# A change to a kernel

A Trainium2 kernel in Tile. Each change is traced through the code before it is run; then its result is given, and at the end why.

## The inputs

From the reference program:

~~~python
D_MODEL = 1024
BATCH = 1
SEQ = 512
DEPTH = 2
CONV_WIDTH = 31
RET_HEADS = 4
RET_QK_DIM = D_MODEL
RET_V_DIM = 2 * D_MODEL
RET_HEAD_QK = RET_QK_DIM // RET_HEADS
RET_HEAD_V = RET_V_DIM // RET_HEADS
RET_CHUNK = 128
ROPE_BASE = 10000.0
FFN_DIM = 2816
FFN_CONV_WIDTH = 3
N_MIXERS = 2
N_CONV_LAYERS = (DEPTH + 1) // 2
N_RET_LAYERS = DEPTH // 2
EPS = 1e-6
kernel_name = "hybrid_conformer_conv_retnet_convffn"
_drawn_inputs = setup_inputs
def setup_inputs(seed: int = 0) -> dict:
    key = jax.random.key(seed)
    ks = jax.random.split(key, 20)
    D, F = D_MODEL, FFN_DIM
    na, nb = N_CONV_LAYERS, N_RET_LAYERS
    def nrm(k, shape, scale):
        return jax.random.normal(k, shape, dtype=jnp.float32) * scale
    ret_in = 2 * RET_QK_DIM + 2 * RET_V_DIM
    return {
        "x": nrm(ks[0], (BATCH, SEQ, D), 1.0),
        "positions": jnp.broadcast_to(jnp.arange(SEQ, dtype=jnp.int32)[None, :], (BATCH, SEQ)),
        "conv_w_in": nrm(ks[1], (na, D, 2 * D), D ** -0.5),
        "conv_dw_w": nrm(ks[2], (na, CONV_WIDTH, D), CONV_WIDTH ** -0.5),
        "conv_dw_b": nrm(ks[3], (na, D), 0.01),
        "conv_ln_g": 1.0 + nrm(ks[4], (na, D), 0.01),
        "conv_ln_b": nrm(ks[5], (na, D), 0.01),
        "conv_w_out": nrm(ks[6], (na, D, D), D ** -0.5),
        "ret_w_in": nrm(ks[7], (nb, D, ret_in), D ** -0.5),
        "ret_gn_g": 1.0 + nrm(ks[8], (nb, RET_V_DIM), 0.01),
        "ret_w_out": nrm(ks[9], (nb, RET_V_DIM, D), RET_V_DIM ** -0.5),
        "ffn_w_in": nrm(ks[10], (DEPTH, D, 2 * F), D ** -0.5),
        "ffn_dw_w": nrm(ks[11], (DEPTH, FFN_CONV_WIDTH, F), FFN_CONV_WIDTH ** -0.5),
        "ffn_dw_b": nrm(ks[12], (DEPTH, F), 0.01),
        "ffn_w_out": nrm(ks[13], (DEPTH, F, D), F ** -0.5),
        "norm_mix_g": 1.0 + nrm(ks[14], (DEPTH, D), 0.01),
        "norm_ffn_g": 1.0 + nrm(ks[15], (DEPTH, D), 0.01),
        "final_g": 1.0 + nrm(ks[16], (D,), 0.01),
    }
def setup_inputs(seed=0):
    import zlib
    import numpy as np
    out = dict(_drawn_inputs(seed))
    spreads = {}
    factors = {'conv_dw_b': 3.586,
     'conv_ln_g': 6.156,
     'conv_ln_b': 6.655,
     'ret_gn_g': 8.0,
     'ffn_dw_b': 7.971,
     'norm_mix_g': 4.522,
     'norm_ffn_g': 5.243,
     'final_g': 5.711}
    for name, (base, spread) in spreads.items():
        noise = np.random.default_rng([zlib.crc32(name.encode()), seed]).standard_normal(out[name].shape)
        drawn = base * np.exp(spread * noise) if base else spread * noise
        out[name] = __import__('jax').numpy.asarray(drawn.astype(out[name].dtype))
    for name, factor in factors.items():
        out[name] = (out[name] * factor).astype(out[name].dtype)
    return out
~~~

## The kernel

This version passes the check below. Parts that the changes do not touch are left out, as marked.

~~~python
from contextlib import ExitStack, nullcontext
import numpy as np
import concourse.bass as bass
import concourse.tile as tile
from concourse import mybir
from concourse._compat import with_exitstack
F32 = mybir.dt.float32
F32R = mybir.dt.float32r
I32 = mybir.dt.int32
AF = mybir.ActivationFunctionType
ALU = mybir.AluOpType
PSUM = bass.MemoryType.PSUM
P = 128
D = 1024
S = 512
KD = D // P
NTB = S // P
CW = 31
H = 4
DK = 256
DV = 512
F = 2816
NF = F // P
EPS = 1e-6
GROUPS = [[(0, 8, False), (8, 14, True), (14, 22, True)], [(0, 6, False), (6, 12, True), (12, 18, True), (18, 22, True)]]
N_WARM = 12
ON_PE = (3, 4, 6, 7)
PHASED = (6, 7)
N_PL = 10
SEQ = ("m0 m1 m2 b3 b4 t0 m3 t1 m4 t2 m5 p3 b6 m6 t5 p4 b7 s m7 c0 c1 c2 p6 c3 c4 c5 c6 h p7 qa e7a w5 ua qb e7b")
SEQ_OUT = {0: "va", 6: "ub vb"}
ON_DVE = 3
SHIFT = (0, 1)
PH = 4
WIDE = 64
ACC = (0, 1, 2, 3, 4, 5, 6)
HALF = {"": (0, S), "a": (0, S // 2), "b": (S // 2, S)}
PAD = CW - 1
NSH = 9
GC = P // PH
NM = NSH * PH * GC
COLS = {"mg": 16, "fg": 16, "dwb": 8, "lng": 8, "lnb": 8, "taps": CW * KD, "dwp": PH * len(PHASED), "fw0": 4 * NF, "fw1": 4 * NF}
N_COLS = sum(COLS.values())
N_CONV = 12
def _out_chunks(f0, f1, small_first):
    n = f1 - f0
    first = n % 4 if small_first and n % 4 else min(4, n)
    sizes = [first] + [4] * ((n - first) // 4) + ([(n - first) % 4] if (n - first) % 4 else [])
    return [(sum(sizes[:i]), m) for i, m in enumerate(sizes)]
def _chunks():
    out, blocks, pairs = [], [], []
    def cols(w, l, r0, nk, *ranges, apart=False):
        out.append((w, l, r0, nk, ranges, apart))
    for c in range(2):
        cols("conv_w_in", 0, 0, 8, (c * P, P), (D + c * P, P))
    for c in range(1, 4):
        cols("conv_w_in", 0, 0, 8, (D + 256 * c, 256))
        cols("conv_w_in", 0, 0, 8, (256 * c, 256))
    for g in range(2):
        for kc in range(2):
            cols("conv_w_out", 0, 512 * kc, 4, (512 * g, 512))
    def ffn(l):
        for f0, f1, by_blocks in GROUPS[l]:
            for f in range(f0, f1, 2):
                if by_blocks:
                    pairs.append(len(out))
                    for kc in range(2):
                        cols("ffn_w_in", l, 512 * kc, 4, (f * P, 256), (F + f * P, 256), apart=True)
                else:
                    cols("ffn_w_in", l, 0, 8, (f * P, 256))
                    cols("ffn_w_in", l, 0, 8, (F + f * P, 256))
            for g in range(2):
                for k0, kn in _out_chunks(f0, f1, l == 1 and f1 == NF and g == 1):
                    cols("ffn_w_out", l, (f0 + k0) * P, kn, (512 * g, 512))
    def qk(h):
        for part in range(2):
            cols("ret_w_in", 0, 0, 8, (D * part + DK * h, DK))
    def vg(h, part):
        for kc in range(2):
            cols("ret_w_in", 0, 512 * kc, 4, (2 * D + 2 * D * part + DV * h, DV))
    def vg_blocks(h):
        blocks.append(len(out))
        for kc, part in ((0, 0), (0, 1), (1, 1), (1, 0)):
            cols("ret_w_in", 0, 512 * kc, 4, (2 * D + 2 * D * part + DV * h, DV))
    def ro(h, groups=(0, 1)):
        for g in groups:
            cols("ret_w_out", 0, DV * h, 4, (512 * g, 512))
    ffn(0)
    qk(0)
    vg(0, 0)
    vg(0, 1)
    for h in range(1, H):
# ... lines 93 to 99 left out
LINE = 256
MAGIC = 12582912.0
TWO_PI = float(np.float32(6.283185))
def inv_two_pi_parts():
    v = 0x28BE60DB9391054A7F09D5F47D4D377036D8A5664F10E4107F9458EAF7AEF158
    parts, shift = [], 256
    for i in range(4):
        w = (v >> (shift - 18 - 16 * i)) & (0x3FFFF if i == 0 else 0xFFFF)
        parts.append(float(w) * 2.0 ** (-18 - 16 * i))
    return parts
@with_exitstack
def trunk(ctx, tc, xt_d, positions, ret_gn_g, final_g, weights_d, cols_d, mats_d, ident_d, decay_d, invf_d, out):
    nc = tc.nc
    pe, act, dve, pool = nc.tensor, nc.scalar, nc.vector, nc.gpsimd
    cp = ctx.enter_context(tc.tile_pool(name="cp", bufs=1))
    wp = ctx.enter_context(tc.tile_pool(name="wp", bufs=1))
    xp = ctx.enter_context(tc.tile_pool(name="xp", bufs=1))
    sp = ctx.enter_context(tc.tile_pool(name="sp", bufs=4))
    pp = ctx.enter_context(tc.tile_pool(name="pp", bufs=8, space=PSUM))
    xp8 = ctx.enter_context(tc.tile_pool(name="xp8", bufs=8))
    conv_scope = ExitStack()
    sp.tile([P, 3 * LINE // 16], F32, tag="pad", bufs=1, name="pad")
    cv = conv_scope.enter_context(tc.tile_pool(name="cv", reuse_waits="tile", bufs=2))
    def psum(name):
        return pp.tile([P, S], F32, tag="ps", name=name)
    def keep_warm(n):
        ps = psum(f"warm{len(warm)}")
        warm.append(ps)
        for _ in range(n):
            pe.matmul(ps[:, :P], ones, ones, start=True, stop=True)
    warm = []
    def pe_in_order():
        return tc.issue_after(next(i for i in reversed(nc.cur_bb.bb.instructions) if i.engine == mybir.EngineType.PE))
# ... lines 133 to 144 left out
    def load_weights(i, ends=None):
        nk, ncol = descs[i]
        raw = wp.tile([P, 2048], F32, tag="wr", bufs=4, name=f"wr{i}")
        raws[i] = raw
        ends = ends or [nk * ncol]
        for o, e in zip([0] + ends, ends):
            with tc.issue_after(behind[i]) if i in behind else nullcontext():
                latest[2] = nc.sync.dma_start(raw[:, o:e], weights_d[i, :, o:e])
            yield
    def split_weights(i, ends=None, unit=None):
        if i not in raws:
            next(load_weights(i))
        yield from split_raw(raws.pop(i), i, i if unit is None else unit, ends)
    def split_raw(raw, i, unit, ends=None):
# ... lines 159 to 161 left out
        def at(k, c0, c1):
            o = (k % per) * ncol
            return his[k // per][:, o + c0:o + c1], los[k // per][:, o + c0:o + c1]
        for s in range(0, nk * ncol, 1024):
            hi = wp.tile([P, 1024], F32R, tag="wh", bufs=4, name=f"wh{unit}_{s}")
            lo = wp.tile([P, 1024], F32R, tag="wl", bufs=4, name=f"wl{unit}_{s}")
# ... lines 168 to 180 left out
    FACTORS = ((0, None), (0, 1), (0, 2), (3, None), (1, 2), (0, 3), (2, None))
    def emit_weights(unit):
        i, n = units[unit]
        if i in pairs:
            for _ in split_raw(pair_factor(i, n), i, unit):
                pass
            return
        if n is None:
            for _ in split_weights(i, unit=unit):
                pass
            return
        if n == 0:
            for j in range(4):
                next(load_weights(i + j))
        to, add = FACTORS[n]
# ... lines 196 to 203 left out
        for _ in split_raw(raw, i, unit):
            pass
    sum_pool = [None]
    def prepare_pair(i):
        for j in (i, i + 1):
            next(load_weights(j))
        w = raws[i, "sum"] = sum_pool[0].tile([P, 1024], F32, tag="ws", bufs=1, name=f"ws{i}")
        dve.tensor_tensor(out=w, in0=raws[i][:, :1024], in1=raws[i][:, 1024:], op=ALU.add)
        pool.dma_start(raws[i][:, 1024:], weights_d[i + 1, :, 1024:], accum_op=ALU.add)
    def pair_factor(i, n):
        for j in (i, i + 2) if n == 3 else (i,):
            if j in pairs and j not in raws:
                prepare_pair(j)
        w11, w12, w = raws[i][:, :1024], raws[i][:, 1024:], raws[i, "sum"]
        w21, w22 = raws[i + 1][:, :1024], raws[i + 1][:, 1024:]
        if n == 1:
            pool.dma_start(w11, w12, accum_op=ALU.add)
        if n == 2:
            pool.dma_start(w21, w11, accum_op=ALU.add)
        return (w11, w21, w, w11, w12, w21, w22)[n]
    def weights_ahead(n):
        while state["emitted"] < min(state["used"] + n, len(units)):
            emit_weights(state["emitted"])
            state["emitted"] += 1
    def weights(ahead=1):
        i = state["used"]
        weights_ahead(1 + ahead)
        state["used"] += 1
        return ready.pop(i)
    def mm3(ps, wh, wl, xh, xl, first, last, **check):
        pe.matmul(ps, wh, xh, start=first, stop=False, **check)
        pe.matmul(ps, wl, xh, start=False, stop=False, **check)
        pe.matmul(ps, wh, xl, start=False, stop=last, **check)
    def mm3_all(pss, ws, xh, xl, first, last):
        for ps, (wh, wl) in zip(pss, ws):
            pe.matmul(ps, wh, xh, start=first, stop=False)
        for ps, (wh, wl) in zip(pss, ws):
            pe.matmul(ps, wl, xh, start=False, stop=False)
        for ps, (wh, wl) in zip(pss, ws):
            pe.matmul(ps, wh, xl, start=False, stop=last)
    ones = cp.tile([P, P], F32, name="ones")
    pool.memset(ones, 1.0)
    keep_warm(N_WARM)
    minus_half = cp.tile([P, NTB], F32, name="minus_half")
    pool.memset(minus_half, -0.5)
    ident = cp.tile([P, P], F32, name="ident")
    prm = cp.tile([P, N_COLS], F32, name="prm")
# ... lines 251 to 257 left out
    N_FIRST = COLS["mg"]
    by_phase = cp.tile([P, PH, WIDE // PH], F32, name="by_phase")
# ... lines 260 to 262 left out
    xs_all = cp.tile([P, KD, S], F32, name="xT")
    xT = [xs_all[:, k, :] for k in range(KD)]
    def rsqrt_small(v, n, name):
        p = v.shape[0]
        y = sp.tile([P, 8], F32, tag="rq_y", name=name + "y")[:p, :n]
        pool.tensor_tensor(out=y, in0=v, in1=minus_half[:p, :n], op=ALU.pow)
        return y
    class Rstd:
        def __init__(self, name):
            self.name = name
        def stats(self, acc):
            name = self.name
            ps = psum(name + "s")
            for tb in range(NTB):
                pe.transpose(ps[:, tb * P:(tb + 1) * P], acc[:, tb * P:(tb + 1) * P], ident)
            v = sp.tile([P, NTB], F32, tag="rs_v", name=name + "v")
            dve.tensor_reduce(out=v, in_=ps.rearrange("p (t f) -> p t f", f=P), axis=mybir.AxisListType.X, op=ALU.add)
            dve.tensor_scalar(out=v, in0=v, scalar1=1.0 / D, scalar2=EPS, op0=ALU.mult, op1=ALU.add)
            self.r = rsqrt_small(v, NTB, name)
        def bcast(self, eng=dve):
            name = self.name
            dg = xp.tile([P, NTB, P], F32, tag="nsq", bufs=2, name=name + "d")
            self.diag = eng.tensor_tensor(out=dg, in0=ident[:, None, :].to_broadcast([P, NTB, P]),
                                          in1=self.r[:, :, None].to_broadcast([P, NTB, P]), op=ALU.mult).ins
            pb = psum(name + "b")
            pe.matmul(pb, ones, dg.rearrange("p t f -> p (t f)"), start=True, stop=True)
            self.rb = xp.tile([P, S], F32, tag="rbc", bufs=2, name=name + "r")
            act.copy(self.rb, pb)
    def split(src, name, tags, hp, gain=None):
        hi = hp.tile([P, S], F32R, tag=tags[0], name=name + "h")
        lo = hp.tile([P, S], F32R, tag=tags[1], name=name + "l")
        if gain is None:
            to_hi, to_lo = (t.rearrange("p (a n) -> p a n", n=src.shape[2]) if len(src.shape) > 2 else t for t in (hi, lo))
            latest[0] = act.copy(to_hi, src)
            latest[1] = dve.tensor_tensor(out=to_lo, in0=src, in1=to_hi.bitcast(F32), op=ALU.subtract)
        else:
            latest[0] = act.activation(hi, src, AF.Copy, scale=gain)
            latest[1] = dve.scalar_tensor_tensor(out=lo, in0=src, scalar=gain, in1=hi.bitcast(F32), op0=ALU.mult, op1=ALU.subtract)
        return hi, lo
    class Norm(Rstd):
        def __init__(self, gain, name):
            super().__init__(name)
            self.gain, self.xs = gain, []
            self.acc = xp.tile([P, S], F32, tag="nacc", bufs=1, name=name + "acc")
        def split(self, k):
            self.xs.append(split(xT[k], f"{self.name}x{k}", ("xh", "xl"), xp8, self.gain[:, k:k + 1]))
        def square(self, k):
            square_into(self.acc, xT[k], k, self.name)
        def add(self, k):
            self.split(k)
            self.square(k)
        def stats(self):
            super().stats(self.acc)
    def square_into(acc, src, k, name):
        if k == 0:
            act.activation(acc, src, AF.Square)
        else:
            sq = xp.tile([P, S], F32, tag="nsq", bufs=2, name=f"{name}sq{k}")
            act.activation(sq, src, AF.Square)
            (pool if k < KD - 1 else dve).tensor_tensor(out=acc, in0=acc, in1=sq, op=ALU.add)
    QB = 32
    def blocks(t):
        return t.rearrange("p (a b q) -> p a b q", a=NTB, q=QB)
    def by_quarter(t):
        return t.rearrange("p (b a q) -> p a b q", a=NTB, q=QB)
    def quarters(dst, src, *engs):
        for p in range(P // QB):
            for c in range(P // QB):
                engs[c % len(engs)].dma_start(dst[c * QB:(c + 1) * QB, :, p, :], src[p * QB:(p + 1) * QB, c, :, :])
# ... lines 332 to 364 left out
    cos = cp.tile([P, S], F32, name="cos")
    sin = cp.tile([P, S], F32, name="sin")
    def rotary_tables(rp):
        homes = [("rbc", 2, xp), ("nacc", 1, xp), ("nsq", 2, xp), ("nsq", 2, xp), ("r0", 1, rp), ("r1", 1, rp)]
        prod, near, turn, *c = (p_.tile([P, S], F32, tag=tag, bufs=n, name=f"rot{j}") for j, (tag, n, p_) in enumerate(homes))
        posi, ang = prod.bitcast(I32), near
        invf = cp.tile([P, 1], F32, name="invf")
        with tc.issue_after(latest[0].ins):
            act.dma_start(posi, positions.partition_broadcast(P))
            act.dma_start(invf, invf_d)
        pool.tensor_copy(ang, posi)
        pool.tensor_scalar(out=ang, in0=ang, scalar1=invf, scalar2=None, op0=ALU.mult)
        q = inv_two_pi_parts()
        def turns(dst, src):
            dve.tensor_scalar(out=near, in0=src, scalar1=MAGIC, scalar2=-MAGIC, op0=ALU.add, op1=ALU.add)
            return dve.tensor_tensor(out=dst, in0=src, in1=near, op=ALU.subtract)
        yield
        with tc.issue_after(latest[1].ins):
            for j in range(2):
                dve.tensor_scalar(out=c[j].bitcast(I32), in0=ang.bitcast(I32), scalar1=-65536, scalar2=None,
                                  op0=ALU.bitwise_and)
                dve.tensor_tensor(out=c[2] if j else ang, in0=ang, in1=c[j], op=ALU.subtract)
        yield
        terms = [(j, i) for j, parts in ((0, 4), (1, 3), (2, 3)) for i in reversed(range(parts))]
        for m, (j, i) in enumerate(terms):
            with tc.issue_after(latest[1].ins):
                dve.tensor_scalar(out=prod, in0=c[j], scalar1=q[i], scalar2=None, op0=ALU.mult)
                if (i, j) == (0, 0):
                    turns(prod, prod)
                turns(prod if m else turn, prod)
                if m:
                    dve.tensor_tensor(out=turn, in0=turn, in1=prod, op=ALU.add)
            yield
        with tc.issue_after(latest[1].ins):
            turns(turn, turn)
            dve.tensor_scalar(out=prod, in0=turn, scalar1=0.25, scalar2=None, op0=ALU.add)
            turns(prod, prod)
        act.activation(sin, turn, AF.Sin, scale=TWO_PI)
        act.activation(cos, prod, AF.Sin, scale=TWO_PI)
    ss0 = sp.tile([P, 1], F32, tag="ss0", bufs=1, name="ss0")
    with conv_scope:
# ... lines 406 to 423 left out
        for k in range(KD):
# ... lines 425 to 431 left out
            for j in range(k - 3, k - 1 if k < KD - 1 else KD):
                sq = late if j == 0 else xp.tile([P, S], F32, tag="rbc" if j > 5 else "nsq", bufs=2, name=f"n0sq{j}")
# ... lines 434 to 440 left out
        for k in range(KD):
            for i in range(2):
                with pe_in_order():
                    mm3_all(first[2 * i:2 * i + 2], [ws[i](k, j * P, (j + 1) * P) for j in range(2)], *x0[k], k == 0,
                            k == KD - 1)
                hook = {(6, 0): n0.stats, (7, 0): n0.bcast}.get((k, i))
                if hook:
                    with pe_in_order():
# ... lines 449 to 451 left out
        def tap(t, k):
            r = t * KD + k
            return at_col["taps"][:, r:r + 1]
        cs, hps, pls = {}, {}, {}
        sh4 = cv.tile([P, P], F32, tag="sh4", bufs=1, name="sh4")
        shift = cv.tile([P, S], F32, tag="shift", bufs=1, name="shift")
        def conv_mm(i, half, which, w, o):
            t0, t1 = HALF[half]
            ps = psum(f"c{which}{i}{half}")[:, :t1 - t0]
            for k in range(KD):
                xh, xl = x0[k]
                mm3(ps, *w(k, o, o + P), xh[:, t0:t1], xl[:, t0:t1], k == 0, k == KD - 1)
            return ps
        mats, phs, gate, gates, taps_end = {}, {}, [None, None], [0], [None]
        def conv_mats(i, _):
            m = cv.tile([P, PH, NM], F32, tag="cmat", bufs=2, name=f"cmat{i}")
            with tc.issue_after(latest[2].ins):
                nc.sync.dma_start(m, mats_d[ON_PE.index(i)])
            mats[i] = [m[:, g].rearrange("p (s q) -> p s q", s=NSH) for g in range(PH)]
        def conv_gated(out, i, half, pg, pa):
            rb = n0.rb
            g = cv.tile([P, S], F32, tag="cgr", bufs=3, name=f"cgr{i}{half}")
            dve.tensor_tensor(out=g, in0=pg, in1=rb, op=ALU.mult)
            act.activation(g, g, AF.Sigmoid)
            g_ins = pool.tensor_tensor(out=g, in0=g, in1=rb, op=ALU.mult).ins
            if i == KD - 1:
                gate.append(g_ins)
            gates[0] += half != "b"
            if len(out.shape) > 2:
                pa, g = (t.rearrange("c (a p) -> c a p", p=PH) for t in (pa, g))
            gate[1] = dve.tensor_tensor(out=out, in0=pa, in1=g, op=ALU.mult).ins
        def conv_phases_in(i, half, pg, pa):
            a0, a1 = (t // PH for t in HALF[half])
            hq = cv.tile([P, PH, P], F32, tag="hq", bufs=2, name=f"hq{i}{half}")
            if i not in phs:
                phs[i] = cv.tile([P, PH, NSH - 1 + P], F32, tag="ph", bufs=2, name=f"ph{i}")
                pool.memset(phs[i][:, :, :NSH - 1], 0.0)
            ph = phs[i]
            conv_gated(hq[:, :, a0:a1].rearrange("c p a -> c a p"), i, half, pg, pa)
            for p in range(PH):
                nc.sync.dma_start(ph[p * GC:(p + 1) * GC, :, NSH - 1 + a0:NSH - 1 + a1], hq[:, p, a0:a1])
        def conv_phases(i, _):
# ... lines 494 to 499 left out
            if i in PHASED:
                yd = cv.tile([P, PH, P], F32, tag="hq", bufs=2, name=f"yd{i}")
                cs[i] = cv.tile([P, PH, P], F32, tag="cs", bufs=8, name=f"cs{i}")
# ... lines 503 to 509 left out
            else:
                cs[i] = cv.tile([P, S], F32, tag="cs", bufs=8, name=f"cs{i}")
                src = cv.tile([P, PH, P], F32, tag="hq", bufs=2, name=f"yb{i}")
                dst = cv.tile([P, PH, P], F32, tag="cgr", bufs=3, name=f"cq{i}")
# ... lines 514 to 520 left out
        def conv_glu(i, half, pg, pa):
            hp = cv.tile([P, PAD + S], F32, tag="hp", bufs=3, name=f"hp{i}")
            pool.memset(hp[:, :PAD], 0.0)
            conv_gated(hp[:, PAD:], i, half, pg, pa)
            hps[i] = hp
        def conv_pool_taps(i):
            hp = hps[i]
            pl = cv.tile([P, S], F32, tag="pla", bufs=2, name=f"pla{i}")
            pls[i] = pl
            for t in range(N_PL):
                if t == 0:
                    act.activation(pl, hp[:, t:t + S], AF.Identity, scale=tap(t, i), bias=dwb[:, i:i + 1])
                else:
                    tm = cv.tile([P, S], F32, tag="plt", bufs=2, name=f"plt{i}_{t}")
                    act.activation(tm, hp[:, t:t + S], AF.Copy, scale=tap(t, i))
                    gate[0] = pool.tensor_tensor(out=pl, in0=pl, in1=tm, op=ALU.add).ins
        def conv_dve_taps(i):
            hp = hps[i]
            a = psum(f"tp{i}")
            for t in range(N_PL, CW):
                if t == N_PL:
                    dve.tensor_scalar(out=a, in0=hp[:, t:t + S], scalar1=tap(t, i), scalar2=None, op0=ALU.mult)
                else:
                    dve.scalar_tensor_tensor(out=a, in0=hp[:, t:t + S], scalar=tap(t, i), in1=a, op0=ALU.mult, op1=ALU.add)
            c = cv.tile([P, S], F32, tag="cs", bufs=8, name=f"cs{i}")
            taps_end[0] = dve.tensor_tensor(out=c, in0=a, in1=pls[i], op=ALU.add).ins
            cs[i] = c
        def step_s(*_):
            ps = psum("cshift")
            for n, i in enumerate(SHIFT):
                pe.matmul(ps, ones, cs[i], start=n == 0, stop=n == len(SHIFT) - 1)
            act.activation(shift, ps, AF.Copy, scale=1.0 / (len(SHIFT) * P))
            for q in range(PH):
                c = slice(q * GC, (q + 1) * GC)
                act.activation(sh4[c], ps[c].rearrange("p (a q) -> p q a", q=PH)[:, q], AF.Copy,
                               scale=1.0 / (len(SHIFT) * P))
        def step_w(n, _):
            ps = psum(f"warm{len(warm)}")
            warm.append(ps)
            h = x0[KD - 1][0]
            for _ in range(n):
                pe.matmul(ps, h[:, :P], h, start=True, stop=True)
        sums, part, yds, added, cuts = {}, {}, {}, [None], []
        def of_half(half):
            return slice(*(t // PH for t in HALF[half]))
        def step_c(i, _):
# ... lines 567 to 578 left out
            sq = xp.tile([P, S], F32, tag="nsq", bufs=2, name=f"lnsq{i}")
            act.activation(sq, c, AF.Square)
            ahead = yds[PHASED[0]][1] if PHASED[0] in yds else None
            for which, t in (("d", c), ("q", sq)):
                ps = dst = part[which]
                if i in PHASED:
                    dst = part[which] = cv.tile([P, PAD + S], F32, tag="hp", bufs=3, name="lnf" + which)[:, :S].rearrange(
# ... lines 586 to 594 left out
        def step_h(*_):
            emit_weights(state["emitted"])
            second[0] = split_weights(state["emitted"] + 1)
            split_behind[state["emitted"] + 1, 0] = added[0],
            next(second[0])
            added[0] = latest[1].ins
            state["emitted"] += 2
        second = [None]
        def step_q(_, half):
            sums[half] = psum("ln" + half)[:P // 2].rearrange("p (w q r) -> p w q r", w=2, r=WIDE)
            for w, which in enumerate("dq"):
                for q in range(PH):
                    pe.matmul(sums[half][:, w, q], part[which][:, q, of_half(half)], ones[:, :WIDE],
                              start=(w, q) == (0, 0), stop=False)
        def step_e(i, half):
            yd, _ = yds[i]
            if half == "a":
                sq = cv.tile([P, PAD + S], F32, tag="hp", bufs=3, name=f"lnsq{i}")[:, :S].rearrange(
# ... lines 613 to 617 left out
            for g in range(PH):
                for w, t in enumerate((yd, sq)):
                    pe.matmul(sums[half][:, w, :, :WIDE // PH], t[:, g, of_half(half)], by_phase, start=False,
                              stop=(g, w) == (PH - 1, 1))
        wts, waiting = {}, []
# ... lines 623 to 635 left out
        def step_t(i, _):
            conv_pool_taps(i)
            conv_dve_taps(i)
        zs = [[xp8.tile([P, S], F32R, tag=tag, name=f"z{i}{tag[1]}") for tag in ("xh", "xl")] for i in range(KD)]
        spreads, late, lns = {}, [None], {}
        def step_u(_, half):
            n = P // 2
            st = sp.tile([P, 2, PH], F32, tag="lnst", bufs=2, name="lnst" + half)[:n]
            m, v = st[:, 0, :], st[:, 1, :]
            msq = sp.tile([P, PH], F32, tag="lnm", bufs=2, name="lnmsq" + half)[:n]
# ... lines 646 to 652 left out
            for j, t in enumerate((m, r)):
                dg = xp.tile([P, S], F32, tag="nsq", bufs=2, name=f"lnd{half}{j}")[:n, :S // 2]
# ... lines 655 to 659 left out
                with pe_in_order():
                    pe.matmul(pbs[j], ones[:n], dg, start=True, stop=True)
                if half == "a" and j == 0:
                    with pe_in_order():
# ... lines 664 to 667 left out
        def step_v(_, half):
# ... lines 669 to 671 left out
            mb = xp.tile([P, S], F32, tag="rbc", bufs=2, name="lnmb" + half)[:, :2 * P]
            latest[0] = act.copy(mb, pm)
            for i in range(KD):
                c = src = cs[i] if i in PHASED else cs[i][:, tok]
                dst, sh = c, mb
                if i in PHASED:
                    if half == "a":
                        lns[i] = cv.tile([P, S], F32, tag="plt", bufs=2, name=f"ln{i}")
# ... lines 680 to 701 left out
        def run(words):
            for word in words.split():
                digits = "".join(c for c in word if c.isdigit())
                with pe_in_order(), ExitStack() as order:
                    for ins in (gate[0], gate[-1], taps_end[0]) if word[0] == "c" and gates[0] == KD else ():
                        order.enter_context(tc.issue_after(ins))
                    steps[word[0]](int(digits or 0), word[1 + len(digits):])
        run(SEQ)
        n1 = Norm(ffn_g[0], "n1")
        proj_out(zs, "co", n1, between=lambda k: run(SEQ_OUT.get(k, "")))
    N2, SKEW = S // 2, 8
    class Factors:
        def __init__(self, norm, xs, pool_, other, in_place=False, skew=SKEW):
            self.norm, self.xs, self.other, self.made = norm, xs, other, {} if in_place else None
            self.sums = []
            for half, ahead, behind_ in ("h", skew, 0), ("l", 0, LINE // 4 - skew if skew else 0):
                t = pool_.tile([P, ahead + 16 * N2 + behind_], F32R, tag=f"s{half}", bufs=1, name=f"{norm.name}s{half}")
                self.sums.append(t[:, ahead:ahead + 16 * N2].rearrange("p (a b n) -> p a b n", a=4, b=4))
        def normed(self, k):
            n = self.norm
            if self.made and k in self.made:
                return self.made[k]
            if self.made is None:
                t = xp.tile([P, S], F32, tag="nsq", bufs=2, name=f"{n.name}n{k}")
            else:
                t = self.made[k] = xT[k]
            dve.scalar_tensor_tensor(out=t, in0=xT[k], scalar=n.gain[:, k:k + 1], in1=n.rb, op0=ALU.mult, op1=ALU.mult)
            return t
        def sums_of(self, k):
            x1, x2 = self.normed(k), self.normed(k + 4)
            lo, hi = slice(0, N2), slice(N2, S)
            a = xp.tile([P, 2, N2], F32, tag="nacc", bufs=1, name=f"{self.norm.name}sa{k}")
# ... lines 734 to 742 left out
        def normed_split(self, k):
            self.xs[k] = split(self.normed(k), f"{self.norm.name}n{k}", ("xh", "xl"), xp8)
        def factor(self, which):
            if which[0] == "s":
                j = int(which[1]) - 1
                return [tuple(u[:, k, j, :] for u in self.sums) for k in range(4)]
            t = slice(0, N2) if which[1] == "1" else slice(N2, S)
            return [tuple(u[:, t] for u in self.xs[k + (4 if which[2] == "2" else 0)]) for k in range(4)]
    def ffn_blocks(fp, l, norm, f0, f1, left, side=None):
        ys = []
        for f in range(f0, f1, 2):
            def bank(which):
                return [psum(f"f{which}{l}_{f + j}")[:, :N2] for j in range(2)]
            def product(pss, which, first=False):
                w = weights()
                for j, ps in enumerate(pss):
                    for k, (xh, xl) in enumerate(left.factor(which)):
                        mm3(ps, *w(k, j * P, (j + 1) * P), xh, xl, first and k == 0, k == 3, skip_group_check=not first)
            def kept(pss, name):
                if l == 0:
                    tiles = [fp.tile([P, N2], F32, tag=name, bufs=2, name=f"{name}{l}_{f + j}") for j in range(2)]
                else:
                    home, n = ("nacc", 1) if name == "q1" else ("nsq", 2)
                    t = xp.tile([P, 2, N2], F32, tag=home, bufs=n, name=f"{name}{l}_{f}")
                    tiles = [t[:, 0], t[:, 1]]
                for t, ps in zip(tiles, pss):
                    act.copy(t, ps)
                return tiles
            lo, hi = slice(0, N2), slice(N2, S)
            aps = [fp.tile([P, S + 32], F32, tag="ap", bufs=2, name=f"ap{l}_{f + j}") for j in range(2)]
            us = [fp.tile([P, S], F32, tag="fy", bufs=2, name=f"fy{l}_{f + j}") for j in range(2)]
            z = bank("z")
            product(z, "x11", True)
            q1 = kept(z, "q1")
            x = bank("x")
            product(x, "x12", True)
            for j in range(2):
                dve.memset(aps[j][:, :2], 0.0)
                dve.tensor_tensor(out=aps[j][:, 2:2 + N2], in0=x[j], in1=q1[j], op=ALU.add)
            p = bank("p")
            product(p, "s1", True)
            product(z, "s2")
            u1 = kept(z, "u1")
            product(z, "s3")
            u2 = kept(z, "u2")
            for j in range(2):
                dve.tensor_tensor(out=us[j][:, hi], in0=p[j], in1=u2[j], op=ALU.subtract)
            product(z, "x22")
            ts = []
            for j in range(2):
                act.copy(aps[j][:, 2 + N2:2 + S], z[j])
                ts.append(taps(fp, l, f + j, aps[j]))
            product(p, "s4")
            for j in range(2):
                dve.tensor_tensor(out=us[j][:, lo], in0=p[j], in1=u1[j], op=ALU.subtract)
                dve.tensor_tensor(out=us[j], in0=us[j], in1=ts[j], op=ALU.mult)
                ys.append(split(us[j], f"y{l}_{f + j}", ("yh", "yl"), fp))
                next(side or iter(()), None)
        return ys
    def taps(fp, l, f, ap):
        def wc(j):
            return fw[l][:, j * NF + f:j * NF + f + 1]
        t = fp.tile([P, S], F32, tag="ft", bufs=3, name=f"ft{l}_{f}")
        act.activation(t, ap[:, 2:2 + S], AF.Identity, scale=wc(2), bias=wc(3))
        dve.scalar_tensor_tensor(out=t, in0=ap[:, 1:1 + S], scalar=wc(1), in1=t, op0=ALU.mult, op1=ALU.add)
        dve.scalar_tensor_tensor(out=t, in0=ap[:, 0:S], scalar=wc(0), in1=t, op0=ALU.mult, op1=ALU.add)
        act.activation(t, t, AF.Silu)
        return t
    def ffn_half(fp, l, norm, f0, f1, hooks=(), side=None, each=None):
        ys, wt, mid = [], {}, {}
        hooks = list(hooks)
        def mm(f):
            if f % 2 == 0:
                wt["a"] = weights()
                wt["u"] = weights()
            o = (f % 2) * P
            mid[f] = []
            for which in "au":
                ps = psum(f"f{which}{l}_{f}")
                for k in range(KD):
                    mm3(ps, *wt[which](k, o, o + P), *norm.xs[k], k == 0, k == KD - 1)
                mid[f].append(ps)
                hook = hooks.pop(0) if hooks else None
                if hook:
                    hook()
        def evac(f):
            pa, pu = mid.pop(f)
            ap = fp.tile([P, S + 32], F32, tag="ap", bufs=2, name=f"ap{l}_{f}")[:, :2 + S]
            pool.memset(ap[:, :2], 0.0)
            dve.tensor_tensor(out=ap[:, 2:], in0=pa, in1=norm.rb, op=ALU.mult)
            t = taps(fp, l, f, ap)
            scaled = pool.tensor_tensor(out=t, in0=t, in1=norm.rb, op=ALU.mult)
            y = fp.tile([P, S], F32, tag="fy", bufs=2, name=f"fy{l}_{f}")
            product = dve.tensor_tensor(out=y, in0=pu, in1=t, op=ALU.mult)
            ys.append(split(y, f"y{l}_{f}", ("yh", "yl"), fp))
            if side is not None and f >= 2:
                with tc.issue_after(scaled.ins), tc.issue_after(product.ins):
                    next(side, None)
        mm(f0)
        for f in range(f0 + 1, f1):
            mm(f)
            evac(f - 1)
            if each is not None:
                next(each, None)
        evac(f1 - 1)
        return ys
    with ExitStack() as es:
        fp = es.enter_context(tc.tile_pool(name="f0", reuse_waits="tile", bufs=8))
        sum_pool[0] = fp
        left = Factors(n1, list(n1.xs), fp, lambda name: fp.tile([P, 2, N2], F32, tag="fy", bufs=2, name=name))
        def sums_of_x():
            yield
            for k in range(4):
                left.sums_of(k)
                yield
        for n, (f0, f1, by_blocks) in enumerate(GROUPS[0]):
            if by_blocks:
                ys = ffn_blocks(fp, 0, n1, f0, f1, left, rot)
            else:
                ys = ffn_half(fp, 0, n1, f0, f1, (None, n1.stats, n1.bcast), each=sums_of_x())
                for k in range(KD):
                    left.normed_split(k)
                rot = rotary_tables(fp)
                next(rot)
            n2 = Norm(mix_g[1], "n2") if f1 == NF else None
            proj_out(ys, f"fo{n}", n2)
        assert next(rot, None) is None
    with ExitStack() as es:
        rt = es.enter_context(tc.tile_pool(name="rt", reuse_waits="tile", bufs=2))
        rt6 = es.enter_context(tc.tile_pool(name="rt6", reuse_waits="tile", bufs=4))
        rt4 = es.enter_context(tc.tile_pool(name="rt4", reuse_waits="tile", bufs=4))
        xs = list(n2.xs)
        rot = [cos, sin]
        def fold():
            for j, t in enumerate((cos, sin)):
                rot[j] = xp.tile([P, S], F32, tag="nsq", bufs=2, name=f"rot{j}")
                pool.tensor_tensor(out=rot[j], in0=t, in1=n2.rb, op=ALU.mult)
        hooks = [n2.stats, n2.bcast, fold]
        left = Factors(n2, xs, rt, lambda name: rt.tile([P, 2, N2], F32, tag="u2", bufs=1, name=name), skew=0)
        def ret_qk(h, yt=None):
            qk, pss = [], []
            for part in range(2):
                w = weights()
                behind_w = latest[0].ins, latest[1].ins
                ps = [psum(f"qk{h}{part}{c}") for c in range(2)]
                pss.append(ps)
                for c in range(2):
                    for k in range(KD):
                        mm3(ps[c], *w(k, c * P, (c + 1) * P), *xs[k], k == 0, k == KD - 1)
                    if hooks:
                        hooks.pop(0)()
            with tc.issue_after(behind_w[0]), tc.issue_after(behind_w[1]):
                ys = ret_y(h - 1, yt) if h else None
            behind_y = latest[1].ins
            if h:
                i, _ = units[state["emitted"]]
                cast_behind[i] = latest[0].ins
                if h < H - 1:
                    split_behind[i, 0] = split_behind[i, 1024] = behind_y,
            rs = rt.tile([P, 5, S], F32, tag="rs", bufs=1, name=f"rs{h}")
            c_, s_ = (cos, sin) if h else rot
            for part in range(2):
                ps = pss[part]
                for c in range(2):
                    a, b = rs[:, 2 * c, :], rs[:, 2 * c + 1, :]
                    with tc.issue_after(behind_y) if h else nullcontext():
                        dve.tensor_tensor(out=a, in0=ps[c], in1=c_, op=ALU.mult)
                        dve.tensor_tensor(out=b, in0=ps[1 - c], in1=s_, op=ALU.mult)
                    pool.tensor_tensor(out=a, in0=a, in1=b, op=ALU.add if c else ALU.subtract)
                    qk.append(split(a, f"qk{h}{part}{c}", ("qvh", "qvl"), rt6))
            if h:
                i = next(j for j in squares if j >= i)
                sums_behind[i] = latest[1].ins
                if h == H - 1:
                    split_behind[i, 0] = split_behind[i, 1024] = latest[1].ins,
            return qk, ys
        def load_gn(h):
            gn = rt.tile([P, DV], F32, tag="gn", bufs=1, name=f"gn{h}")
            act.dma_start(gn, ret_gn_g[:, DV * h:DV * (h + 1)].partition_broadcast(P))
            return gn
        def gated(g, src, gn, **scale):
            act.activation(g, src, AF.Silu, **scale)
            pool.tensor_tensor(out=g, in0=g, in1=gn, op=ALU.mult)
        def ret_vg(h, part):
            res = []
            if part:
                gn = load_gn(h)
                gg = rt.tile([P, NTB, DV], F32, tag="gg", bufs=1, name=f"gg{h}")
# ... lines 931 to 947 left out
        def ret_vg_blocks(h):
            gn = load_gn(h)
            gg = rt.tile([P, NTB, DV], F32, tag="gg", bufs=1, name=f"gg{h}")
            v = [None] * NTB
            def product(ps, which, first=False):
                w = weights()
                for tb in range(2):
                    for k, (xh, xl) in enumerate(left.factor(which)):
                        t = slice(tb * P, (tb + 1) * P)
                        mm3(ps[tb], xh[:, t], xl[:, t], *w(k, 0, 512), first and k == 0, k == 3, skip_group_check=not first)
            def kept(ps, name, tiles):
                for t, p in zip(tiles, ps):
                    act.copy(t, p)
                return tiles
            z, p, x = ([psum(f"vg{h}{which}{tb}") for tb in range(2)] for which in "zpx")
            product(z, "x11", True)
            q1 = kept(z, "q1", [xp.tile([P, S], F32, tag="nsq", bufs=2, name=f"q{h}{tb}") for tb in range(2)])
            product(p, "s1", True)
            product(z, "s2")
            u1 = kept(z, "u1", [xp.tile([P, S], F32, tag="rbc", bufs=2, name=f"u{h}{tb}") for tb in range(2)])
            product(x, "x12", True)
            for tb in range(2):
                t = rt.tile([P, DV], F32, tag="sct", bufs=2, name=f"vs{h}{tb}")
# ... lines 971 to 973 left out
            u2 = kept(z, "u2", [xp.tile([P, S], F32, tag="nacc", bufs=1, name=f"uu{h}0"),
                                rt.tile([P, S], F32, tag="u2", bufs=1, name=f"uu{h}1")])
# ... lines 976 to 987 left out
        def ret_scores(h, qk, pss):
            (q0, q1, k0, k1) = qk
            dm = rt.tile([P, S], F32, tag="dm", bufs=1, name=f"dm{h}")
            act.dma_start(dm, decay_d[h])
            both = rt.tile([P, 5, S], F32R, tag="rs", bufs=1, name=f"sch{h}").rearrange("p a s -> p (a s)")
            sc, o = [], 0
            for j in range(NTB):
# ... lines 995 to 1000 left out
                t = rt.tile([P, S], F32, tag="sct", bufs=2, name=f"sct{h}{j}")
# ... lines 1002 to 1008 left out
        def ret_o(h, sc, v, gg):
            mv = sp.tile([P, NTB, 2], F32, tag="mv", bufs=2, name=f"mv{h}")
            pso = []
            for i in range(NTB):
# ... lines 1013 to 1016 left out
                st = sp.tile([P, 6], F32, tag="bst", bufs=2, name=f"bst{h}{i}")
# ... lines 1018 to 1020 left out
            var = sp.tile([P, NTB], F32, tag="gvar", bufs=2, name=f"gvar{h}")
            dve.tensor_scalar(out=var, in0=mv[:, :, 1], scalar1=EPS, scalar2=None, op0=ALU.add)
            r = rsqrt_small(var, NTB, f"gr{h}")
            nb = sp.tile([P, NTB], F32, tag="gnb", bufs=2, name=f"gnb{h}")
            dve.scalar_tensor_tensor(out=nb, in0=mv[:, :, 0], scalar=-1.0, in1=r, op0=ALU.mult, op1=ALU.mult)
            for i in range(NTB):
                t = rt.tile([P, DV], F32, tag="sct", bufs=2, name=f"on{h}{i}")
                act.activation(t, pso[i], AF.Identity, scale=r[:, i:i + 1], bias=nb[:, i:i + 1])
                pool.tensor_tensor(out=gg[i], in0=gg[i], in1=t, op=ALU.mult)
        def ret_t(h, gg):
            if h == H - 1:
                return gg
            sq = rt.tile([P, 5, S], F32, tag="rs", bufs=1, name=f"yq{h}")[:, :4].rearrange(
                "p c (e i q) -> p c e i q", i=NTB, q=QB)
            for i in range(NTB):
                dve.transpose(sq[:, :, :, i, :].rearrange("p c e q -> p e c q"),
                              gg[i].rearrange("p (e c q) -> p e c q", e=4, q=QB))
            yt = rt.tile([P, 4, 4, P], F32, tag="gg", bufs=1, name=f"yt{h}")
            yt = yt.rearrange("p b e n -> p e b n")
            quarters(yt, sq.rearrange("p c e i q -> p c e (i q)"), nc.sync, nc.scalar)
            return yt
        def ret_y(h, yt):
            if h == H - 1:
                ys = []
                for e in range(4):
                    ps = psum(f"yt{h}{e}")
                    for i in range(NTB):
                        pe.transpose(ps[:, i * P:(i + 1) * P], yt[i][:, e * P:(e + 1) * P], ident)
                    ys.append(split(ps, f"yt{h}{e}", ("yth", "ytl"), rt4))
                return ys
            return [split(yt[:, e], f"yt{h}{e}", ("yth", "ytl"), rt4) for e in range(4)]
        qk, _ = ret_qk(0)
# ... lines 1053 to 1065 left out
        for h in range(1, H):
            qk, ys = ret_qk(h, yt)
            proj_out(ys, f"ro{h - 1}", None, order=by_quarter, groups=(0,) if h == H - 1 else (0, 1))
            sc = ret_scores(h, qk, None)
            v, gg = ret_vg_blocks(h)
            ret_o(h, sc, v, gg)
            yt = ret_t(h, gg)
        proj_out(ys, f"ro{H - 2}", None, order=by_quarter, groups=(1,))
        ys = ret_y(H - 1, yt)
        n3 = Norm(ffn_g[1], "n3")
        proj_out(ys, f"ro{H - 1}", n3)
    with ExitStack() as es:
        fp = es.enter_context(tc.tile_pool(name="f1", reuse_waits="tile", bufs=6))
        lp = es.enter_context(tc.tile_pool(name="lp", reuse_waits="tile", bufs=1))
        xt = lp.tile([P, NTB, 4, KD * QB], F32, name="xt")
        sum_pool[0] = fp
        fgb = (cos, sin)
        for g in range(2):
            act.dma_start(fgb[g], final_g[512 * g:512 * (g + 1)].partition_broadcast(P))
        lefts = []
        def between():
            xq = fp.tile([P, SKEW + 16 * N2], F32, tag="sh", bufs=1, name="xq")[:, SKEW:].rearrange(
# ... lines 1088 to 1092 left out
            left = Factors(n3, list(n3.xs), fp, lambda name: fp.tile([P, 2, N2], F32, tag="fy", bufs=2, name=name), True)
# ... lines 1094 to 1100 left out
        ssq = sp.tile([P, NTB, 2], F32, tag="ssq", bufs=1, name="ssq")
        def finish(n, g, tb, ps):
            d = xt[:, tb].rearrange("p a (k q) -> p k a q", q=QB)[:, 4 * g:4 * g + 4]
            if n < len(GROUPS[1]) - 1:
                dve.tensor_tensor(out=d, in0=blocks(ps), in1=d, op=ALU.add)
                return
            dv, d = d, xT[2 * tb + g]
            dve.tensor_tensor(out=blocks(d), in0=blocks(ps), in1=dv, op=ALU.add)
            j = xp.tile([P, S], F32, tag="nsq", bufs=2, name=f"junk{tb}{g}")
# ... lines 1110 to 1115 left out
            vv = sp.tile([P, 1], F32, tag="fv", name=f"fv{tb}")
# ... lines 1117 to 1121 left out
            nc.sync.dma_start(out[0, tb * P:(tb + 1) * P, 512:], d)
        for n, (f0, f1, by_blocks) in enumerate(GROUPS[1]):
            if by_blocks:
                ys = ffn_blocks(fp, 1, n3, f0, f1, lefts[0])
            else:
                side = between()
                ys = ffn_half(fp, 1, n3, f0, f1, (None, n3.stats, n3.bcast), each=side)
                for _ in side:
                    pass
            nk = len(ys)
            for g in range(2):
                last = n == len(GROUPS[1]) - 1 and g == 1
                ps = [psum(f"lo{n}{g}{tb}") for tb in range(NTB)]
                groups = []
                for k0, kn in _out_chunks(f0, f1, last):
                    groups += [(k0 + k, k, w) for w in [weights()] for k in range(kn)]
                    if last and k0 + kn < nk and k0 > 0:
                        continue
                    for tb in range(NTB):
                        for f, k, w in groups:
                            yh, yl = ys[f]
                            mm3(ps[tb], yh[:, tb * P:(tb + 1) * P], yl[:, tb * P:(tb + 1) * P], *w(k, 0, 512),
                                f == 0, f == nk - 1)
# ... lines 1145 to 1148 left out
def _constants():
    ident = np.eye(P, dtype=np.float32)
    gamma = 1.0 - np.exp2(-5.0 - np.arange(H, dtype=np.float64))
    dist = np.arange(S)[None, :] - np.arange(P)[:, None]
    decay = np.where(dist[None] >= 0, gamma[:, None, None] ** np.maximum(dist, 0)[None], 0.0) * DK ** -0.5
    e = np.arange(0, DK, 2, dtype=np.float32) / np.float32(DK)
    invf = np.float32(1.0) / np.power(np.float64(10000.0), e.astype(np.float64)).astype(np.float32)
    return {"ident": ident, "decay": decay.astype(np.float32), "invf": invf.astype(np.float32).reshape(P, 1)}
def _matrices(w):
    t = PH * np.arange(NSH)[None, :, None] + np.arange(PH)[None, None, :] - np.arange(PH)[:, None, None]
    padded = np.concatenate([w, np.zeros((1, D), w.dtype)])
    v = padded[np.where((t >= 0) & (t < CW), CW - 1 - t, CW)]
    v = v.reshape(PH, NSH, PH, KD, GC, PH)[:, :, :, list(ON_PE)]
    m = np.zeros((len(ON_PE), PH, GC, PH, NSH, PH, GC), w.dtype)
    for c in range(GC):
        m[:, :, c, :, :, :, c] = v[..., c, :].transpose(3, 0, 4, 1, 2)
    return m.reshape(len(ON_PE), P, PH, NM)
def _packed(inputs):
    chunks = _chunks()[0]
    out = np.zeros((len(chunks), P, 2048), np.float32)
    for i, (name, l, r0, nk, ranges, apart) in enumerate(chunks):
        w = np.asarray(inputs[name])[l, r0:r0 + nk * P].reshape(nk, P, -1)
        rows = [w[:, :, c0:c0 + n] for c0, n in ranges]
        rows = np.concatenate([t.transpose(1, 0, 2).reshape(P, -1) for t in (rows if apart else [np.concatenate(rows, axis=2)])],
                              axis=1)
        out[i, :, :rows.shape[1]] = rows
    return out
def _columns(inputs):
    def col(*names):
        return np.concatenate([np.asarray(inputs[n])[i].reshape(-1, P) for n, i in names]).T
    dwp = np.asarray(inputs["conv_dw_b"])[0].reshape(KD, GC, PH)
    parts = {"mg": col(("norm_mix_g", 0), ("norm_mix_g", 1)), "fg": col(("norm_ffn_g", 0), ("norm_ffn_g", 1)),
             "dwb": col(("conv_dw_b", 0)), "lng": col(("conv_ln_g", 0)), "lnb": col(("conv_ln_b", 0)),
             "taps": col(("conv_dw_w", 0)),
             "dwp": np.concatenate([np.tile(dwp[i], (PH, 1)) for i in PHASED], axis=1)}
    for l in range(2):
        parts[f"fw{l}"] = col(("ffn_dw_w", l), ("ffn_dw_b", l))
    assert [parts[n].shape[1] for n in COLS] == list(COLS.values())
    return np.concatenate([parts[n] for n in COLS], axis=1)
def kernel(**inputs):
    import concourse.bacc as _bacc
    from concourse.bass_utils import run_bass_kernel_spmd as _run
    nc = _bacc.Bacc("TRN2", target_bir_lowering=False, num_devices=1, dynamic_dma_scratch_size=1024)
    arrays, args = {}, []
    def give(name, a):
        a = np.ascontiguousarray(a)
        arrays[f"in_{name}_dram"] = a
        args.append(nc.dram_tensor(f"in_{name}_dram", a.shape, mybir.dt.from_np(a.dtype), kind="ExternalInput").ap())
# ... lines 1197 to 1204 left out
    args.append(nc.dram_tensor("out_0_dram", (1, S, D), F32, kind="ExternalOutput").ap())
    with tile.TileContext(nc, schedule_with_timeline_sim=True) as tc:
        trunk(tc, *args)
    r = _run(nc, [arrays], core_ids=[0])
    return r.results[0]["out_0_dram"]
~~~

## The check

Each version is built for the chip and then run in the instruction-level simulator with its race detector on. The run must end, and the outputs must be finite and agree with the reference within bounds. A version can fail by a data race, a semaphore race, a deadlock, NaN or inf, wrong values, a read of memory that it has not written, or a refusal by the build. The simulator fills memory that was never written with NaN and refuses most reads of bytes that still belong to an earlier tile. Tile gives a tile its slot at its first write; tiles of one tag take their slots in the order in which the code first writes them, while other ready work may be reordered; a deadlock over slots is found when the kernel is built.

## Change 1, to the kernel above

~~~diff
--- before.py
+++ after.py
@@ -22,7 +22,7 @@
 F = 2816
 NF = F // P
 EPS = 1e-6
-GROUPS = [[(0, 8, False), (8, 14, True), (14, 22, True)], [(0, 6, False), (6, 12, True), (12, 18, True), (18, 22, True)]]
+GROUPS = [[(0, 4, False), (4, 10, True), (10, 14, True), (14, 22, True)], [(0, 6, False), (6, 12, True), (12, 18, True), (18, 22, True)]]
 N_WARM = 12
 ON_PE = (3, 4, 6, 7)
 PHASED = (6, 7)
~~~

### Trace

1. The diff has one hunk with one line, the first list of `GROUPS`. Layer 0 goes from (0,8) half, (8,14) blocks, (14,22) blocks to (0,4) half, (4,10) blocks, (10,14) blocks, (14,22) blocks. It touches the chunk list of `_chunks`, the trips of `ffn_half` and `ffn_blocks`, `proj_out` calls, the generators `rot` and `sums_of_x()`, and the tags `sh`, `sl`, `yh`, `yl`, `ws`. Layer 1 is unaltered.

2. Coverage of f: 0-4, 4-10, 10-14, 14-22 tile the 22 blocks with no gap, and the last has `f1 == NF`, so `n2` is still made once. All starts are even, so `if f % 2 == 0` in `mm` takes both weight chunks at f = 0 and f = 2.

3. Do the packed chunks follow? `ffn(l)` iterates over the same `GROUPS[l]`, and `_packed` uses `_chunks()`. `_out_chunks(0,4)` gives [(0,4)]; (4,10) gives sizes [4,2]; (10,14) gives [4]; (14,22) gives [4,4]. The block groups add `pairs` entries for f = 4,6,8, 10,12 and 14..20. The consumer of the out chunks, `proj_out`, and part of `_chunks` are left out, so any index fixed there cannot be checked.

4. Does `pair_factor` reach a wrong chunk? At n == 3 it tests `for j in (i, i + 2)` with `if j in pairs`. For the last pair of group (10,14), i + 2 is a `ffn_w_out` chunk, not in `pairs`, so it is skipped. Each pair consists of two chunks in the printed list, which matches `raws[i + 1]`.

5. Are the `ys` slots enough? `yh` and `yl` come from `fp` with `bufs=8`; the groups make 4, 6, 4 and 8 tiles. The largest is 8, as held by the first and the last group before.

6. Is `rot` exhausted for `assert next(rot, None) is None`? `rotary_tables` yields once, once again, and then once for each of the 4 + 3 + 3 = 10 terms, which is 12 yields. One `next(rot)` follows the half group, so 11 yields and the end remain, 12 calls. `ffn_blocks` calls `next(side or iter(()), None)` once per f: 6 + 4 + 8 = 18 calls. The assertion holds.

7. Do the hooks still run in four f's? They are popped once per bank: `mm(0)` takes None and `n1.stats`, `mm(1)` takes `n1.bcast`. `evac(0)` comes after `mm(1)`, so `norm.rb` exists by then.

8. Does `each=sums_of_x()` still finish? In `ffn_half` the loop `for f in range(f0 + 1, f1)` runs `next(each, None)` once per trip. With (0,8) there were 7 trips; with (0,4) there are 3, at f = 1, 2, 3. The generator starts with a bare `yield`, then `left.sums_of(k)` and `yield` for k = 0..3, so it needs five calls to perform all four sums.
   - f = 1: stops at the bare yield; nothing is written.
   - f = 2: `left.sums_of(0)`.
   - f = 3: `left.sums_of(1)`.
   - `evac(f1 - 1)` follows with no further `next`.
   Calls for k = 2 and k = 3 never happen.

9. Does another line drain it? Layer 1 has `for _ in side: pass` after its `ffn_half`. Layer 0 passes the generator inline and keeps no name for it; what follows is `left.normed_split(k)`, which writes only `self.xs[k]`, and `rotary_tables`. Printed code has no other call of `left.sums_of` in layer 0. The body of `sums_of` is partly left out, but it takes `self.normed(k), self.normed(k + 4)`, so its call for k = 0 or 1 has the sources of that k only.

10. Who reads the missing parts? Group (4,10) runs `product(p, "s1", True)`, where `left.factor("s1")` returns `tuple(u[:, k, j, :] for u in self.sums) for k in range(4)`. The matmuls with k = 2 and 3 take `sums[:, 2, 0, :]` and `sums[:, 3, 0, :]` of tiles `sh` and `sl`. Those tiles own their slots through the k = 0 writes, but the bytes of rows 2 and 3 were never written under that name. The pool `f0` opens after `conv_scope` closes, so the bytes may be an earlier tile's leftovers or NaN fill. No semaphore can cure it, because no producer exists.

11. Is an earlier fault visible? The half group and the "x11" and "x12" products read `left.xs`, of which `normed_split` replaces all eight entries first. Those are complete.

12. Weighing: the missing `sums_of(2)` and `sums_of(3)` are certain on every schedule, and the first reader is the "s1" product of the first block group. The expected failure is an unwritten or stale read at the PE; NaN in the output is the weaker alternative label for the same fault.

Verdict before the run: it reads memory that it has not written, or goes out of bounds (chance of passing: 2 in 100).

### Result

The version read memory that it had not written, or went out of bounds.

~~~text
RuntimeError: Attempt to read data for sbuf tensor n1sh_1810 (id: 251) accessed memory that's potentially conflicting with
  - hp1_353 (line 522, id: 73)
  - cq3_860 (line 513, id: 152)
  - lnfd_1181 (line 585, id: 183)
~~~

## Trying a fix

Steps 8 to 10 found this fault: `n1sh_1810` is tile `sh` of `left`, whose rows for k = 2 and 3 have no writer, so its bytes still belong to `hp1_353`, `cq3_860` and `lnfd_1181`. The repair has to run the generator to its end, as layer 1 does.

~~~diff
--- before.py
+++ after.py
@@ -860,5 +860,8 @@
                 ys = ffn_blocks(fp, 0, n1, f0, f1, left, rot)
             else:
-                ys = ffn_half(fp, 0, n1, f0, f1, (None, n1.stats, n1.bcast), each=sums_of_x())
+                sums_left = sums_of_x()
+                ys = ffn_half(fp, 0, n1, f0, f1, (None, n1.stats, n1.bcast), each=sums_left)
+                for _ in sums_left:
+                    pass
                 for k in range(KD):
                     left.normed_split(k)
~~~

The loop makes the calls for k = 2 and 3 after `ffn_half` and before the first `s1` product, with `n1.rb` live and `xT` not yet updated by `proj_out`. Their `nsq`, `nacc` and `fy` tiles come before those of `rotary_tables`, as before. The chunk count stays the same, 22 input and 12 output chunks. Left-out lines and the added rounding of four more blocks in the factored products remain the risk, likely small. Chance of passing: 87 in 100.

The patched version passed the check.

The run confirms that the drained generator closes the fault with the new groups kept; the patched version was not run on a chip. The patch cures: both missing sums are made before their readers, and no part of the change is given up. It moves those two sums behind `ffn_half`, so they lose their interleaving with its trips. The forecast's guess at left-out lines held in this check.

## Why change 1 failed

A generator advances only when something calls `next` on it, and `each` is advanced once per trip of `for f in range(f0 + 1, f1)`. That is f1 - f0 - 1 calls, against the five that the four sums need. Before the change the (0, 8) group gave seven, so the missing drain did no harm. By the code, a chip would multiply stale bytes into the layer's output, so it would be harmed too (not run).

The trace in hindsight. The forecast was right. Step 8 decided it by setting the three trips against the five calls; step 9 showed that layer 0 has no drain, and step 10 found the "s1" reader. The result answers step 10's doubt between leftovers and NaN fill in part: bytes of the refused read belonged to convolution tiles. Steps 3 and 9 leaned in part on left-out lines of `_chunks`, `proj_out` and `sums_of`; the patched version keeps the new groups and passes, so step 3's doubt closes as far as this check goes. Step 11 is false in one point: the half group does not read `left.xs`. `ffn_half` reads `norm.xs`, which is `n1.xs`, and it runs before `normed_split`; among the products, "x11", "x12" and "x22" of the block groups read the replaced `left.xs`. The slip does not touch the verdict.

To carry over. When a loop's trip count shrinks, count the `next` calls that it gives to any generator riding on it, against the calls that the generator needs, and look for a line that drains the rest before the first reader.
